# A change to a kernel

A Trainium2 kernel in Tile. Each change is traced through the code before it is run; then its result is given, and at the end why.

## The inputs

From the reference program:

~~~python
D_MODEL = 1024
BATCH = 1
SEQ = 256
DEPTH = 1
DA_HEADS = 8
DA_HEAD_DIM = 64
DA_V_DIM = 2 * DA_HEAD_DIM
DA_QK_W = DA_HEADS * 2 * DA_HEAD_DIM
DA_V_W = DA_HEADS * DA_V_DIM
Q_BLOCK = 128
DIL_PAIRS = ((128, 1), (512, 4), (2048, 16))
DIL_HEADS_PER_GROUP = 4
DIL_HEADS = DIL_HEADS_PER_GROUP * len(DIL_PAIRS)
DIL_HEAD_DIM = 64
DIL_W = DIL_HEADS * DIL_HEAD_DIM
DIL_OUT_W = DIL_HEADS_PER_GROUP * DIL_HEAD_DIM
N_BRANCH = 2
IN_COLS = 2 * DA_QK_W + DA_V_W + 3 * DIL_W + N_BRANCH * D_MODEL
ROPE_THETA = 500000.0
ROT_DIM = 16
D_FF = 2816
EPS = 1e-6
NEG = -1e30
N_META = 16
D_HY = 512
HY_GROUPS = 8
HY_SHORT = 3
HY_EMB = 33
HY_BANDS = (HY_EMB - 1) // 2
HY_FFN = 64
HY_TARGET = 1e-2
HY_DECAY_HI = 0.3
HY_DECAY_LO = 1.5
D_RG = 1024
RG_HEADS = 8
RG_HEAD_DIM = D_RG // RG_HEADS
RG_CONV = 4
RG_C = 8.0
PEER_HEADS = 8
N_KEYS = 128
N_EXPERTS = N_KEYS * N_KEYS
D_KEY = 256
D_HALF = D_KEY // 2
PEER_TOPK = 16
PEER_CHUNK = 16
D_IN = 3 * D_HY + 2 * D_RG + 2 * D_MODEL
def setup_inputs(seed=0):
    out = dict(first_inputs(seed))
    for name, value in second_inputs(seed + 1).items():
        if name != "x":
            out[name + "_2"] = value
    return out
def setup_inputs(seed=0):
    import zlib
    import numpy as np
    out = dict(_drawn_inputs(seed))
    spreads = {}
    factors = {'g_final_2': 8.287,
     'g_mix_2': 2.815,
     'b_gate_2': 7.675,
     'hy_conv_b_2': 2.895,
     'hy_b1_2': 2.889,
     'hy_freq_2': 8.0,
     'rg_gate_b_2': 27.47,
     'g_ffn_2': 30.728,
     'rg_conv_b_2': 6.03}
    for name, (base, spread) in spreads.items():
        noise = np.random.default_rng([zlib.crc32(name.encode()), seed]).standard_normal(out[name].shape)
        drawn = base * np.exp(spread * noise) if base else spread * noise
        out[name] = __import__('jax').numpy.asarray(drawn.astype(out[name].dtype))
    for name, factor in factors.items():
        out[name] = (out[name] * factor).astype(out[name].dtype)
    return out
~~~

## The kernel

This version passes the check below. Parts that the changes do not touch are left out, as marked.

~~~python
import math
from contextlib import ExitStack
from itertools import chain
import numpy as np
import concourse.bass as bass
from concourse import mybir
from concourse._compat import with_exitstack
F32 = mybir.dt.float32
F32R = mybir.dt.float32r
BF16 = mybir.dt.bfloat16
I32 = mybir.dt.int32
U32 = mybir.dt.uint32
AF = mybir.ActivationFunctionType
ALU = mybir.AluOpType
AX = mybir.AxisListType
PSUM = bass.MemoryType.PSUM
D = 1024
T = 256
META = 16
L = T + META
NFF = 22
EPS = 1e-6
NEG = -1e30
THETA = 500000.0
LAG = 4
KORD = (0, 2, 4, 6, 1, 3, 5, 7)
SWAP = list(range(8, 16)) + list(range(8)) + list(range(16, 32))
HALVES = (slice(0, 512), slice(512, 1024))
FREE_ACC, FREE_MM = ("tr", "tr", "acc", "acc"), ("tr", "tr", "mm", "mm")
DA_SCALE = 0.125
LAM_INIT = 0.8 - 0.6 * math.exp(-0.3 * 0)
TC = ((0, 91), (91, 91), (182, 90))
NF = L + 1
FC = 91
RAW, NH, NL, AHEAD = 3, 4, 4, 4
MAGIC = 12582912.0
INV2PI = float(np.float32(1.0 / (2.0 * math.pi)))
TWO_PI = 2.0 * math.pi
PI_A = float(np.float32(6.28125))
PI_B = float(np.float32(TWO_PI - 6.28125))
PI_C = float(np.float32(TWO_PI - 6.28125 - float(np.float32(TWO_PI - 6.28125))))
PRE1, PREM, PRE2, MIX, FFN = range(5)
POST1, POSTM, POST2, FINAL = range(4)
def _col_blocks(w, nk, per):
    k, c = w.shape
    a = w.reshape(nk, 128, c // (128 * per), per, 128).transpose(2, 1, 3, 0, 4)
    return a.reshape(-1, 128, 1024)
def _row_blocks(w):
    return w.reshape(-1, 128, 1024)
def _ffn_stream(w_gu, w_down):
    gu = _col_blocks(w_gu, 8, 1)
    dn = _row_blocks(w_down)
    out = []
    for j in range(NFF):
        out += [gu[j], gu[NFF + j]]
        if 0 < j < NFF - 2:
            out.append(dn[j - 1])
    out += dn[NFF - 3], dn[NFF - 2], dn[NFF - 1]
    return out
GATES_A = 2
MIX_ORDER = [(0, 0), (0, 1), (0, 2), (1, 0), (1, 1), (1, 2)]
def _stream(a):
# ... lines 63 to 65 left out
    units += [_row_blocks(va)[k] for k in KORD]
    qb, kb = _col_blocks(qa, 8, 1), _col_blocks(ka, 8, 1)
    for h in range(8):
        units += [qb[h], kb[h]]
    qb, kb = _col_blocks(qd, 8, 1), _col_blocks(kd, 8, 1)
    vb = vd.reshape(2, 4, 128, 3, 256).transpose(3, 0, 2, 1, 4).reshape(6, 128, 1024)
    gab, gbb = _col_blocks(ga, 8, 1), _col_blocks(gb, 8, 1)
    gates = [w for c in range(8) for w in (gab[c], gbb[c])]
    for n, (s, g) in enumerate(MIX_ORDER):
        units += [qb[2 * g + s], kb[2 * g + s]]
        if n == 2:
            units += list(vb) + gates[:2 * GATES_A]
# ... lines 78 to 96 left out
COLS = {}
# ... lines 98 to 100 left out
    def put(name, x):
        nonlocal n
        COLS[name] = n
        n += x.shape[1]
        parts.append(x.astype(np.float32, copy=False))
    def chan(x):
        return np.ascontiguousarray(x.reshape(-1, 128).T)
    def pad(x):
        return np.concatenate([x, np.zeros((128 - x.shape[0], x.shape[1]), np.float32)], axis=0)
# ... lines 110 to 129 left out
def _constants():
# ... lines 131 to 142 left out
    f = np.arange(NF)
    ang = 2.0 * math.pi * ((t[:, None] * f[None, :]) % (2 * L)) / (2 * L)
    fwd = np.zeros((91, 2, 3, NF), np.float32)
    dec = np.zeros((91, 3, 512), np.float32)
# ... lines 147 to 149 left out
    for i, (t0, n) in enumerate(TC):
        fwd[:n, 0, i] = np.cos(ang[t0:t0 + n])
        fwd[:n, 1, i] = np.sin(ang[t0:t0 + n])
        dec[:n, i] = decay[t0:t0 + n]
    c["dft"] = fwd
# ... lines 155 to 158 left out
    for i in range(3):
        a = ang[META:, i * FC:(i + 1) * FC].T
        ww = wf[i * FC:(i + 1) * FC, None] / (2 * L)
        inv[:, 0, i] = ww * np.cos(a)
# ... lines 163 to 167 left out
    c["zT"] = np.ascontiguousarray(z.T)
    c["iota"] = np.broadcast_to(np.arange(128, dtype=np.float32), (128, 128)).copy()
    return c
def host_layout(a):
    a = {k: np.ascontiguousarray(v) for k, v in a.items()}
    d = {}
    d["x"] = a["x"][0]
    d["pos"] = a["positions"]
    d["ws"], d["us"], d["vs"] = _stream(a)
    d["meta"] = a["meta_2"]
# ... lines 178 to 187 left out
class Stream:
    def __init__(self, nc, pool, srcs):
        self.nc, self.pool = nc, pool
        self.src = [s[i] for s in srcs for i in range(s.shape[0])]
        self.raw, self.out = {}, {}
        self.loaded = self.done = self.used = 0
        self.pool_every = 0
    def load_to(self, n):
        while self.loaded < min(n, len(self.src)):
            t = self.pool.tile([128, 1024], F32, tag="raw", name="raw", bufs=RAW)
            self.nc.sync.dma_start(t, self.src[self.loaded])
            self.raw[self.loaded] = t
            self.loaded += 1
    def split_to(self, n):
        nc = self.nc
        while self.done < min(n, len(self.src)):
# ... lines 204 to 206 left out
            h = self.pool.tile([128, 1024], F32R, tag="wh", name="wh", bufs=NH)
            lo = self.pool.tile([128, 1024], F32R, tag="wl", name="wl", bufs=NL)
# ... lines 209 to 213 left out
            self.load_to(i + 1 + RAW)
    def next(self, ahead=AHEAD):
        i = self.used
        self.used += 1
        self.split_to(i + ahead)
        return self.out.pop(i)
class Pump:
    def __init__(self):
        self.active = []
    def add(self, gen):
        self.active.append(gen)
    def step(self):
        for g in list(self.active):
            try:
                next(g)
            except StopIteration:
                self.active.remove(g)
    def drain(self):
        while self.active:
            self.step()
@with_exitstack
def body(ctx, tc, a, o, upto=99):
    nc = tc.nc
    ctx.enter_context(tc.manual_schedule())
    P0 = ctx.enter_context(tc.tile_pool(name="p0", bufs=1))
    PS = ctx.enter_context(tc.tile_pool(name="ps", bufs=1, space=PSUM))
    ws = Stream(nc, P0, [a["ws"], a["us"], a["vs"]])
    pump = Pump()
    def psum(tag):
        return PS.tile([128, 512], F32, tag=tag, name=tag, bufs={"mm": 2, "acc": 3, "od": 1, "tr": 2}[tag])
    def accs():
        return [psum("acc"), psum("acc"), psum("acc"), psum("od")]
    def cols(name, i=0, n=1):
        k = COLS[name] + i
        return col_t[:, k:k + n]
    def mm3(out, lh, ll, rh, rl, start, stop):
        nc.tensor.matmul(out, lh, rh, start=start, stop=False)
        nc.tensor.matmul(out, lh, rl, start=False, stop=False)
        nc.tensor.matmul(out, ll, rh, start=False, stop=stop)
    def gemm_w(out, w, xs, nk=8, base=0):
        h, lo = w
        for n in range(nk):
            sl = slice((base + n) * 128, (base + n + 1) * 128)
            mm3(out, h[:, sl], lo[:, sl], xs[0][n], xs[1][n], n == 0, n == nk - 1)
    def gemm_pair(outs, xs, shared=False):
        ws_ = [ws.next(), ws.next(AHEAD - 1)]
        for low in range(2):
            for n, k in enumerate(KORD):
# ... lines 262 to 270 left out
    def keep_busy(n):
        pt = psum("mm")
        for _ in range(n):
            nc.tensor.matmul(pt[:, :128], ident, ident, start=True, stop=True)
    def gemm_rows(acc, w, xh, xl, start, stop):
        h, lo = w
        for tt in range(2):
            ts_ = slice(tt * 128, tt * 128 + 128)
            for hf in range(2):
                cs = slice(hf * 512, hf * 512 + 512)
                mm3(acc[2 * tt + hf], xh[:, ts_], xl[:, ts_], h[:, cs], lo[:, cs], start, stop)
    def split(h, lo, src, eng=None):
        nc.scalar.copy(h, src)
        (eng or nc.vector).tensor_tensor(lo, src, h.bitcast(F32), op=ALU.subtract)
    xctx = ctx.enter_context(ExitStack())
    PX = xctx.enter_context(tc.tile_pool(name="px", bufs=1))
    ident = P0.tile([128, 128], F32, name="ident")
    col_t = P0.tile([128, a["cols"].shape[1]], F32, name="col_t")
    nhalf = P0.tile([128, 16], F32, name="nhalf")
    hT = P0.tile([128, 8, L], F32R, tag="hT", name="hT")
    lT = P0.tile([128, 8, L], F32R, tag="lT", name="lT")
    x = PX.tile([128, 2, D], F32, name="x")
# ... lines 293 to 300 left out
    def gain(i, pool):
        g = pool.tile([128, D], F32, tag="gain", name="gain", bufs=1)
        nc.gpsimd.dma_start(g, a["gains"][i:i + 1, :].to_broadcast([128, D]))
        return g
    xs_all = ([hT[:, k, :] for k in range(8)], [lT[:, k, :] for k in range(8)])
    xs_x = ([hT[:, k, META:L] for k in range(8)], [lT[:, k, META:L] for k in range(8)])
    def inv_root(r, s, eps):
        p, n = r.shape
        nc.gpsimd.tensor_scalar(r, s, eps, None, op0=ALU.add)
        nc.gpsimd.tensor_tensor(r, r, nhalf[:p, :n], op=ALU.pow)
    def row_sum(pool, src, p=128):
        sq = pool.tile([128, D], F32, tag="junk", name="junk", bufs=1)
        r = pool.tile([128, 1], F32, tag="rstd", name="rstd", bufs=4)
        nc.scalar.activation(sq[:p], src, AF.Square, scale=1.0 / 32.0, accum_out=r[:p])
        return r[:p]
    def finish(acc, ops):
        for n, i in ((0, 0), (0, 1), (1, 0), (1, 1), (0, 2), (0, 3), (1, 2), (1, 3)):
            (h, lo), xh, xl = ops[n]
            ts_, cs = slice(i // 2 * 128, i // 2 * 128 + 128), slice(i % 2 * 512, i % 2 * 512 + 512)
            mm3(acc[i], xh[:, ts_], xl[:, ts_], h[:, cs], lo[:, cs], False, n == 1)
    class RowNorm:
        def __init__(self, pool, src, junk, factor=1.0):
            self.src, self.sq = src, junk
            self.k, self.eps = 1.0 / (32.0 * factor), EPS / (factor * factor)
            self.ss = pool.tile([128, 2], F32, tag="ssq2", name="ssq2", bufs=4)
            self.r = pool.tile([128, 1], F32, tag="rstd", name="rstd", bufs=4)
        def half(self, hf):
            nc.scalar.activation(self.sq, self.src(hf), AF.Square, scale=self.k, accum_out=self.ss[:, hf:hf + 1])
            if hf == 0:
                nc.gpsimd.tensor_scalar(self.ss[:, :1], self.ss[:, :1], self.eps, None, op0=ALU.add)
        def root(self):
            nc.gpsimd.tensor_tensor(self.r, self.ss[:, :1], self.ss[:, 1:2], op=ALU.add)
            nc.gpsimd.tensor_tensor(self.r, self.r, nhalf[:, :1], op=ALU.pow)
            return self.r
    def close(pool, acc, g, factor, gi, tags, early=lambda n: None):
        pts = [psum(t) for t in tags]
        jk = pool.tile([128, 512], F32, tag="junk", name="junk", bufs=1)
        nx = [RowNorm(pool, lambda hf, tt=tt: x[:, tt, HALVES[hf]], jk) for tt in range(2)]
        ny = g is not None and [RowNorm(pool, lambda hf, tt=tt: acc[2 * tt + hf], jk, factor) for tt in range(2)]
        ys = [pool.tile([128, D], F32, tag="xn", name="xn", bufs=2) for tt in range(2)]
        def gained(tt):
            for hf, sl in enumerate(HALVES):
                nc.vector.tensor_tensor(ys[tt][:, sl], acc[2 * tt + hf], g[:, sl], op=ALU.mult)
        def update(tt, r):
            for sl in HALVES:
                nc.vector.scalar_tensor_tensor(x[:, tt, sl], ys[tt][:, sl], r, x[:, tt, sl], op0=ALU.mult, op1=ALU.add)
        def added(tt):
            for hf, sl in enumerate(HALVES):
                nc.vector.tensor_tensor(x[:, tt, sl], acc[2 * tt + hf], x[:, tt, sl], op=ALU.add)
        def turn(tt, r, act):
            y = ys[tt]
            nc.vector.tensor_scalar(y[:, HALVES[0]], x[:, tt, HALVES[0]], r, None, op0=ALU.mult)
            if act:
                nc.scalar.activation(y[:, HALVES[1]], x[:, tt, HALVES[1]], AF.Copy, scale=r)
            else:
                nc.vector.tensor_scalar(y[:, HALVES[1]], x[:, tt, HALVES[1]], r, None, op0=ALU.mult)
            if tt == 0:
                keep_busy(8 if acc is None else 6 if g is None else 16)
            for k in range(8):
                c = k % 2 * T + tt * 128
                nc.tensor.transpose(pts[k // 2][:, c:c + 128], y[:, k * 128:k * 128 + 128], ident)
        if g is not None:
            for hf in range(2):
                ny[0].half(hf)
            gained(0)
            update(0, ny[0].root())
            for hf in range(2):
                ny[1].half(hf)
            gained(1)
            r = ny[1].root()
        elif acc is not None:
            added(0)
        for hf in range(2):
            nx[0].half(hf)
        r0 = nx[0].root()
        if g is not None:
            update(1, r)
        elif acc is not None:
            added(1)
        nx[1].half(0)
        turn(0, r0, False)
        nx[1].half(1)
        r1 = nx[1].root()
        early(1)
        turn(1, r1, True)
        early(2)
        for k in KORD:
            c = k % 2 * T
            evac_norm(pts[k // 2][:, c:c + T], k, gi, META, T)
    def evac_norm(src, k, gi, c0, n):
        h, lo = hT[:, k, c0:c0 + n], lT[:, k, c0:c0 + n]
        g = cols("g_pre", gi * 8 + k)
        nc.scalar.activation(h, src, AF.Copy, scale=g)
        nc.vector.scalar_tensor_tensor(lo, src, g, h.bitcast(F32), op0=ALU.mult, op1=ALU.subtract)
    def norm_meta(pool, gi):
        meta = pool.tile([META, D], F32, name="meta")
        nc.gpsimd.dma_start(meta, a["meta"])
        yield
        r = row_sum(pool, meta, META)
        yield
        inv_root(r, r, EPS)
        nc.vector.tensor_scalar(meta, meta, r, None, op0=ALU.mult)
        yield
        pt = psum("tr")
        for k in range(8):
            nc.tensor.transpose(pt[:, k * META:k * META + META], meta[:, k * 128:k * 128 + 128], ident[:META, :META])
        yield
        for k in range(8):
            evac_norm(pt[:, k * META:k * META + META], k, gi, 0, META)
            if k == 3:
                yield
    def ffn(pool, gpost, gi, tags):
        acc = accs()
        hs = {}
        def down(j):
            ah, al = hs.pop(j)
            gemm_rows(acc, ws.next(), ah, al, j == 0, j == NFF - 1)
        for j in range(NFF):
            pt = psum("mm")
            if j:
                gemm_w(pt[:, :T], ws.next(), xs_x)
                gemm_w(pt[:, T:], ws.next(), xs_x)
            else:
                gemm_pair((pt[:, :T], pt[:, T:]), xs_x, True)
            s = pool.tile([128, T], F32, tag="silu", name="silu", bufs=2)
            nc.scalar.activation(s, pt[:, :T], AF.Silu)
            av = pool.tile([128, T], F32, tag="av", name="av", bufs=2)
            nc.vector.tensor_tensor(av, s, pt[:, T:], op=ALU.mult)
            ah = pool.tile([128, T], F32R, tag="ah", name="ah", bufs=3)
            al = pool.tile([128, T], F32R, tag="al", name="al", bufs=3)
            split(ah, al, av)
            hs[j] = (ah, al)
            if 0 < j < NFF - 2:
                down(j - 1)
            pump.step()
        pump.drain()
        down(NFF - 3)
        finish(acc, [(ws.next(AHEAD - n), *hs.pop(j)) for n, j in enumerate((NFF - 2, NFF - 1))])
        close(pool, acc, gpost, 0.5, gi, tags)
    def dump():
        for tt in range(2):
            nc.sync.dma_start(o[tt * 128:(tt + 1) * 128, :], x[:, tt, :])
    def range_reduce(pool, out, arg, shift, shape):
        k = pool.tile(shape, F32, tag="rr_k", name="rr_k", bufs=1)
        nc.vector.tensor_scalar(k, arg, INV2PI, shift / TWO_PI, op0=ALU.mult, op1=ALU.add)
        nc.vector.tensor_scalar(k, k, MAGIC, None, op0=ALU.add)
        nc.vector.tensor_scalar(k, k, -MAGIC, None, op0=ALU.add)
        nc.vector.scalar_tensor_tensor(out, k, -PI_A, arg, op0=ALU.mult, op1=ALU.add)
        nc.vector.scalar_tensor_tensor(out, k, -PI_B, out, op0=ALU.mult, op1=ALU.add)
        nc.vector.scalar_tensor_tensor(out, k, -PI_C, out, op0=ALU.mult, op1=ALU.add)
        if shift:
            nc.vector.tensor_scalar(out, out, shift, None, op0=ALU.add)
        nc.vector.tensor_scalar(out, out, 3.1415925, -3.1415925, op0=ALU.min, op1=ALU.max)
    mctx = ctx.enter_context(ExitStack())
    MC = mctx.enter_context(tc.tile_pool(name="mc", bufs=1))
    identb = MC.tile([128, 128], BF16, name="identb")
    masks = MC.tile([128, 3, 2, T], BF16, name="masks")
    posi = MC.tile([128, T], I32, name="posi")
    ropeC = MC.tile([128, T], F32, name="ropeC")
    ropeS = MC.tile([128, T], F32, name="ropeS")
    ones = MC.tile([64, 128], F32, name="ones")
    lprod = MC.tile([64, 2], F32, name="lprod")
    lexp = MC.tile([128, 2], F32, name="lexp")
    nlam = MC.tile([128, 1], F32, name="nlam")
    def mixer_tables(FP):
        nc.gpsimd.dma_start(identb, a["identb"])
        nc.gpsimd.dma_start(masks, a["masks"])
        nc.gpsimd.dma_start(posi, a["pos"].to_broadcast([128, T]))
        ang = FP.tile([128, T], F32, name="ang")
        nc.vector.tensor_copy(ang, posi)
        nc.vector.tensor_scalar(ang, ang, cols("inv"), None, op0=ALU.mult)
        yield
        yield
        range_reduce(FP, ropeS, ang, 0.0, [128, T])
        yield
        range_reduce(FP, ropeC, ang, math.pi / 2, [128, T])
        nc.scalar.activation(ropeS, ropeS, AF.Sin)
        nc.scalar.activation(ropeC, ropeC, AF.Sin)
        nc.vector.tensor_scalar(ropeS, ropeS, cols("sign"), None, op0=ALU.mult)
        yield
        nc.gpsimd.memset(ones, 1.0)
        nc.gpsimd.tensor_tensor(lprod, cols("lam", 0, 2)[:64], cols("lam", 2, 2)[:64], op=ALU.mult)
        yield
        lps = psum("tr")
        nc.tensor.matmul(lps[:, :2], ones, lprod, start=True, stop=True)
        yield
        nc.scalar.activation(lexp, lps[:, :2], AF.Exp)
        nc.vector.tensor_tensor(nlam, lexp[:, 1:2], lexp[:, 0:1], op=ALU.subtract)
        nc.vector.tensor_scalar(nlam, nlam, -LAM_INIT, None, op0=ALU.add)
    def first_splits(n):
        ws.pool_every = 1
        ws.split_to(n)
        ws.pool_every = 0
    with tc.tile_pool(name="ffn1", bufs=1) as FP:
        close(FP, None, None, 1.0, PRE1, FREE_ACC, first_splits)
        pump.add(mixer_tables(FP))
        ffn(FP, gain(POST1, FP), PREM, FREE_MM)
    if upto == 1:
        return dump()
    with tc.tile_pool(name="mix", bufs=1) as MP:
        va = MP.tile([128, 2, D], F32, tag="va", name="va")
        ov = MP.tile([128, 2, 8, 128], F32, name="ov")
        oaH = MP.tile([128, 8, T], F32R, name="oaH")
        oaL = MP.tile([128, 8, T], F32R, name="oaL")
        vz = MP.tile([128, 2, 12, 128], F32, name="vz")
        kdiag = [MP.tile([128, 2, T], F32, name=f"kdiag{i}") for i in range(3)]
        for t in kdiag:
            nc.gpsimd.memset(t, 0.0)
        nc.gpsimd.memset(vz, 0.0)
        kd_n = [0]
        acc = accs()
        for n, k in enumerate(KORD):
            gemm_rows(acc, ws.next(), hT[:, k, META:L], lT[:, k, META:L], n == 0, n == 7)
        for tt in range(2):
            for hf in range(2):
                sl = slice(hf * 512, hf * 512 + 512)
                if hf:
                    nc.scalar.copy(va[:, tt, sl], acc[2 * tt + hf])
                else:
                    nc.vector.tensor_copy(va[:, tt, sl], acc[2 * tt + hf])
        def qk_block(qk, i):
            pt = psum("mm")
            gemm_w(pt[:, :T], ws.next(), xs_x)
            nc.scalar.copy(qk[:, i, :], pt[:, :T])
        def qk_tile():
            return MP.tile([128, 2, T], F32, tag="qk", name="qk", bufs=3)
        def rope_pair(qk, res):
            sw = MP.tile([128, 2, T], F32, tag="sw", name="sw", bufs=2)
            kd = kdiag[kd_n[0] % 3]
            kd_n[0] += 1
            yield
            nc.vector.stream_shuffle(sw, qk, SWAP)
            yield
            nc.gpsimd.tensor_tensor(qk, qk, ropeC[:, None, :].to_broadcast([128, 2, T]), op=ALU.mult)
            nc.vector.tensor_tensor(sw, sw, ropeS[:, None, :].to_broadcast([128, 2, T]), op=ALU.mult)
            qr = MP.tile([128, T], F32, tag="qr", name="qr", bufs=2)
            nc.vector.tensor_tensor(qr, qk[:, 0], sw[:, 0], op=ALU.add)
            for c in range(2):
                ps_ = slice(c * 64, c * 64 + 64)
                nc.vector.tensor_tensor(kd[ps_, c, :], qk[ps_, 1], sw[ps_, 1], op=ALU.add)
            res.append((qr, kd))
            yield
        def scores(qr, kd, mask):
            out = []
            for qt in range(2):
                sc = psum("acc")
                if mask is not None:
                    nc.tensor.matmul(sc, identb, masks[:, mask, qt][:, None, :].to_broadcast([128, 2, T]),
                                     start=True, stop=False)
                nc.tensor.matmul(sc, qr[:, qt * 128:qt * 128 + 128], kd.rearrange("p a t -> p (a t)"),
                                 start=mask is None, stop=True)
                out.append(sc.rearrange("p (a t) -> p a t", a=2))
            return out
        def exps(sc, e, mx, nb, ls):
            for qt in range(2):
                nc.vector.tensor_reduce(mx[:, qt, :], sc[qt], axis=AX.X, op=ALU.max)
                nc.vector.tensor_scalar(nb[:, qt, :], mx[:, qt, :], -DA_SCALE, None, op0=ALU.mult)
                for c in range(2):
                    nc.scalar.activation(e[:, qt, c, :], sc[qt][:, c, :], AF.Exp, bias=nb[:, qt, c:c + 1],
                                         scale=DA_SCALE, accum_out=ls[:, qt, c:c + 1])
        def transpose4(src):
            pt = psum("tr")
            v = pt.rearrange("p (k q) -> p k q", k=2)
            for qt in range(2):
                for kc in range(2):
                    nc.tensor.transpose(v[:, kc, qt * 128:qt * 128 + 128],
                                        src[:, qt, kc * 128:kc * 128 + 128], ident)
            return v
        def diff_head(h, qk):
            res = []
            yield from rope_pair(qk, res)
            qr, kd = res[0]
            sc = scores(qr, kd, None)
            yield
            e = MP.tile([128, 2, 2, T], F32, tag="e", name="e", bufs=2)
            mx = MP.tile([128, 2, 2], F32, tag="mx", name="mx", bufs=2)
            nb = MP.tile([128, 2, 2], F32, tag="nb", name="nb", bufs=2)
            ls = MP.tile([128, 2, 2], F32, tag="ls", name="ls", bufs=2)
            exps(sc, e, mx, nb, ls)
            yield
            nc.vector.reciprocal(ls, ls)
            nc.vector.tensor_scalar(nb[:, :, 1], ls[:, :, 1], nlam, None, op0=ALU.mult)
# ... lines 583 to 589 left out
            aT = MP.tile([128, 2, T], F32, tag="aT", name="aT", bufs=2)
# ... lines 591 to 602 left out
        def subln():
            while len(heads_done) < 8:
                yield
            sq = MP.tile([128, 2, 8, 128], F32, tag="big", name="sq", bufs=1)
            ss = MP.tile([128, 2, 8], F32, name="ss")
# ... lines 608 to 617 left out
            for c in range(4):
                sl = (slice(None), c // 2, slice(4 * (c % 2), 4 * (c % 2) + 4))
                nc.gpsimd.tensor_tensor(ov[sl], ov[sl], ss[sl][:, :, None].to_broadcast([128, 4, 128]), op=ALU.mult)
                yield
            while lock[:1] != [0]:
# ... lines 623 to 644 left out
        odH = MP.tile([128, 2, T], F32R, name="odH")
        odL = MP.tile([128, 2, T], F32R, name="odL")
        dl = {}
        def dil_scores(s, g, qk):
# ... lines 649 to 654 left out
            if g == 0:
                dl[s] = (MP.tile([128, 3, 2, 2, T], F32, tag="big2", name="ed", bufs=1),
                         MP.tile([128, 3, 2, 2], F32, tag="mxd", name="mxd", bufs=2),
                         MP.tile([128, 3, 2, 2], F32, tag="nbd", name="nbd", bufs=2),
                         MP.tile([128, 3, 2, 2], F32, tag="lsd", name="lsd", bufs=2))
# ... lines 660 to 664 left out
            m = MP.tile([128, 2, 2], F32, tag="md", name="md", bufs=2)
            nc.vector.tensor_tensor(m, mx[:, 0], mx[:, 1], op=ALU.max)
            nc.vector.tensor_tensor(m, m, mx[:, 2], op=ALU.max)
            nc.vector.tensor_tensor(mx, mx, m[:, None, :, :].to_broadcast([128, 3, 2, 2]), op=ALU.subtract)
            nc.scalar.activation(mx, mx, AF.Exp, scale=DA_SCALE)
            nc.vector.tensor_tensor(ls, ls, mx, op=ALU.mult)
            nc.vector.tensor_tensor(m, ls[:, 0], ls[:, 1], op=ALU.add)
            nc.vector.tensor_tensor(m, m, ls[:, 2], op=ALU.add)
            nc.vector.reciprocal(m, m)
            nc.vector.tensor_tensor(mx, mx, m[:, None, :, :].to_broadcast([128, 3, 2, 2]), op=ALU.mult)
            for gg in range(3):
                for c in range(2):
# ... lines 677 to 686 left out
            for n in range(8):
                if 1 <= n <= 6:
                    es[n - 1] = MP.tile([128, 2, T], F32, tag="eT", name="eT", bufs=2)
# ... lines 690 to 702 left out
        def gate_blocks(c0, c1):
            if not sg:
                sg.extend(MP.tile([128, 8, T], F32, tag=t, name=f"sg_{t}") for t in ("va", "big"))
            for c in range(c0, c1):
                for i in range(2):
                    pt = psum("mm")
                    gemm_w(pt[:, :T], ws.next(), xs_x)
                    if i:
                        nc.scalar.copy(sg[i][:, c, :], pt[:, :T])
                    else:
                        nc.vector.tensor_copy(sg[i][:, c, :], pt[:, :T])
                    pump.step()
        for n, (s, g) in enumerate(MIX_ORDER):
# ... lines 716 to 721 left out
            if n == 2:
                pump.add(subln())
                for gg in range(3):
                    pt = psum("mm")
                    for kh in range(2):
                        h, lo = ws.next()
                        for tt in range(2):
                            for k in range(4):
# ... lines 730 to 746 left out
        for c in range(8):
            pt = psum("mm")
            gemm_w(pt[:, :T], ws.next(), oxs)
            nc.vector.tensor_tensor(sg[0][:, c, :], pt[:, :T], sg[0][:, c, :], op=ALU.mult)
            pump.step()
# ... lines 752 to 754 left out
        def merge_out():
            c, m = merged.pop(0)
            split(hT[:, c:c + 2, META:L], lT[:, c:c + 2, META:L], m)
        for b in range(4):
            if b % 2 == 0:
                w = ws.next()
            pt = psum("acc")
            for j in range(2):
                gemm_w(pt[:, j * T:j * T + T], w, dxs, nk=2, base=2 * (2 * (b % 2) + j))
            c = 2 * b
            m = MP.tile([128, 2, T], F32, tag="xn", name="mg", bufs=2)
# ... lines 766 to 773 left out
        for k in range(6):
            gemm_rows(acc, ws.next(), hT[:, k, META:L], lT[:, k, META:L], k == 0, False)
        finish(acc, [(ws.next(AHEAD - n), hT[:, k, META:L], lT[:, k, META:L]) for n, k in enumerate((6, 7))])
        close(MP, acc, g, 1.0, PRE2, FREE_ACC)
    mctx.close()
# ... lines 779 to 781 left out
    PH = hctx.enter_context(tc.tile_pool(name="ph", bufs=1))
    dft = PH.tile([91, 2, 3, NF], F32, name="dft")
    idft = PH.tile([91, 2, 3, T], F32, name="idft")
    spec = PH.tile([91, 2, 3, 512], F32, name="spec")
    nc.gpsimd.dma_start(dft, a["dft"])
    nc.gpsimd.dma_start(idft, a["idft"])
    cdec = PH.tile([128, 16], F32, name="cdec")
    ncd = PH.tile([128, 16], F32, name="ncd")
# ... lines 790 to 802 left out
    def filt(HP):
        decay = HP.tile([91, 3, 512], F32, name="decay")
        zT = HP.tile([33, L], F32, name="zT")
        w1 = HP.tile([33, 64], F32, name="w1")
        w2 = HP.tile([64, 64], F32, name="w2")
        w3 = HP.tile([65, 1024], F32, name="w3")
        skip = HP.tile([1, 512], F32, name="skip")
        for t, n in ((decay, "decay"), (zT, "zT"), (w1, "hy_w1"), (w2, "hy_w2"), (w3, "hy_w3"), (skip, "skip")):
            nc.gpsimd.dma_start(t, a[n])
        hd = HP.tile([65, L], F32, name="hd")
        hr = HP.tile([64, L], F32, name="hr")
        nc.gpsimd.memset(hd, 1.0)
        yield
        for n, (w, src) in enumerate(((w1, zT), (w2, hd[:64]))):
# ... lines 817 to 821 left out
            ha = HP.tile([64, L], F32, tag="ha", name="ha", bufs=1)
# ... lines 823 to 825 left out
        ks = HP.tile([91, 3, 512], F32, name="ks")
        kd = HP.tile([91, 3, 512], F32, name="kd")
        kf = HP.tile([91, 512], F32, name="kf")
        kb = HP.tile([91, 512], F32, name="kb")
# ... lines 830 to 852 left out
    with tc.tile_pool(name="ffn2", bufs=1) as FP:
        pump.add(chain(rg_decay(), norm_meta(FP, MIX), filt(FP)))
        ffn(FP, gain(POST2, FP), MIX, FREE_ACC)
    if upto == 3:
        return dump()
    with tc.tile_pool(name="b2", bufs=1) as BP:
        rxp = BP.tile([128, 8, L + 6], F32, tag="rxp", name="rxp")
        nc.gpsimd.memset(rxp, 0.0)
        xc = [BP.tile([128, 8, L], F32, name=f"xc{d}") for d in range(2)]
        rr = BP.tile([128, 8, L], F32, tag="rr", name="rr")
        ii = BP.tile([128, 8, L], F32, tag="ii", name="ii")
        aa = BP.tile([128, 8, L], F32, name="aa")
        got = {"rx": 0, "conv": 0, "hy": 0, "sig": False}
        def rg_taps(b, first):
            for d in range(2):
                out = xc[d][:, b, :]
                for j in ((0,) if first else (1, 2, 3)):
                    off = 3 - j if d == 0 else 3 + j
                    src = rxp[:, b, off:off + L]
                    w = cols("rg_w", (d * 4 + j) * 8 + b)
                    if first:
                        nc.gpsimd.tensor_scalar(out, src, w, cols("rg_b", d * 8 + b), op0=ALU.mult, op1=ALU.add)
                    else:
                        nc.vector.scalar_tensor_tensor(out, src, w, out, op0=ALU.mult, op1=ALU.add)
        def rg_conv():
            for b in range(9):
                while got["rx"] <= min(b, 7):
                    yield
                if b:
                    rg_taps(b - 1, False)
                    got["conv"] = b
                if b < 8:
                    rg_taps(b, True)
                yield
        def gate_load(d):
            gate_w = BP.tile([128, 16, 128], F32, tag="gate_w", name="gate_w")
            nc.scalar.dma_start(gate_w, a["gate_w"][:, d * 16:d * 16 + 16, :])
            return gate_w
        def gate_mm(d, gate_w, b):
            pts = []
            for g in range(2):
                pt = psum("od" if b % 2 and g else "acc")
                nc.tensor.matmul(pt[:, :L], gate_w[:, g * 8 + b, :], xc[d][:, b, :], start=True, stop=True)
                pts.append(pt)
            return pts
        def gate_out(d, pts, b):
            for g, dst in ((0, rr), (1, ii)):
                nc.scalar.activation(dst[:, b, :], pts[g][:, :L], AF.Sigmoid,
                                     bias=cols("gate_b", (d * 2 + g) * 8 + b))
        def rg_gates(d, gate_w):
            for b in range(8):
                while got["conv"] < min(b + 3, 8):
                    yield
                pts = gate_mm(d, gate_w, b)
                yield
                gate_out(d, pts, b)
# ... lines 909 to 926 left out
        def rg_scan(d, b):
            nc.vector.tensor_tensor(rr[:, b, :], rr[:, b, :], xc[d][:, b, :], op=ALU.mult)
            if d == 0:
                nc.vector.tensor_tensor_scan(xc[d][:, b, :], aa[:, b, :], rr[:, b, :], 0.0, op0=ALU.mult, op1=ALU.add)
            else:
                nc.vector.tensor_tensor_scan(xc[d][:, b, ::-1], aa[:, b, ::-1], rr[:, b, ::-1], 0.0,
                                             op0=ALU.mult, op1=ALU.add)
                nc.gpsimd.tensor_tensor(xc[0][:, b, META:], xc[0][:, b, META:], xc[1][:, b, META:], op=ALU.add)
        glg = []
        late = []
        def gate_sigmoid(b):
            t = glg[b // 8][:, b % 8, :]
            nc.scalar.activation(t, t, AF.Sigmoid, bias=cols("b_gate", b))
# ... lines 940 to 967 left out
        for b in range(8):
            if b < 2:
                pt = first[b]
            else:
                pt = psum("mm")
                ws.pool_every = 2
                gemm_w(pt[:, :L], ws.next(), xs_all)
            nc.scalar.copy(rxp[:, b, 3:3 + L], pt[:, :L])
            pump.step()
            got["rx"] = b + 1
        hyp = BP.tile([128, L + 2], F32, name="hyp0"), BP.tile([128, L + 2], F32, name="hyp1")
        for t in hyp:
            nc.gpsimd.memset(t, 0.0)
        hu = BP.tile([128, 12, L], F32, tag="hu", name="hu")
        vt = BP.tile([91, 3, 512], F32, name="vt")
        hyH = BP.tile([128, 4, T], F32R, tag="meta", name="hyH")
        hyL = BP.tile([128, 4, T], F32R, tag="gain", name="hyL")
        def hyena():
# ... lines 986 to 992 left out
            for f in range(3):
# ... lines 994 to 1001 left out
                us = BP.tile([91, 2, 512], F32, tag="junk", name="us", bufs=1)
                tmp = BP.tile([91, 2, 512], F32, tag="xn", name="tmp", bufs=2)
# ... lines 1004 to 1024 left out
        for n in range(12):
            blk = 4 + n if n < 8 else n - 8
            pt = psum("mm")
            gemm_w(pt[:, :L], ws.next(), xs_all)
            t = hyp[n % 2]
            nc.scalar.copy(t[:, 1:1 + L], pt[:, :L])
            out = hu[:, n, :]
            for j in range(3):
                w = cols("hy_w", j * 12 + blk)
                if j == 0:
                    nc.vector.tensor_scalar(out, t[:, 0:L], w, cols("hy_b", blk), op0=ALU.mult, op1=ALU.add)
                else:
                    nc.vector.scalar_tensor_tensor(out, t[:, j:j + L], w, out, op0=ALU.mult, op1=ALU.add)
            if 4 <= n < 8:
                nc.gpsimd.tensor_tensor(out, out, hu[:, n - 4, :], op=ALU.mult)
            if n == 9:
                pump.add(hyena())
            pump.step()
        for b in range(16):
            if b % 8 == 0:
                glg.append(BP.tile([128, 8, T], F32, tag="rxp" if b else "glg", name=f"glg{b // 8}"))
            pt = psum("mm")
            gemm_w(pt[:, :T], ws.next(), xs_x)
            if got["sig"]:
                nc.scalar.activation(glg[b // 8][:, b % 8, :], pt[:, :T], AF.Sigmoid, bias=cols("b_gate", b))
            else:
                nc.scalar.copy(glg[b // 8][:, b % 8, :], pt[:, :T])
                late.append(b)
            pump.step()
        while got["hy"] < 4:
            pump.step()
        ws.pool_every = 0
        while late[:1] and late[0] < 8:
            gate_sigmoid(late.pop(0))
        hxs = ([hyH[:, k, :] for k in range(4)], [hyL[:, k, :] for k in range(4)])
        th = BP.tile([128, 8, T], F32, tag="hu", name="th")
        def hy_out(i):
            pt = psum("mm")
            w = ws.next()
            for j in range(2):
                gemm_w(pt[:, j * T:j * T + T], w, hxs, nk=4, base=4 * j)
            nc.vector.tensor_tensor(th[:, 2 * i:2 * i + 2, :], pt.rearrange("p (a t) -> p a t", a=2),
                                    glg[0][:, 2 * i:2 * i + 2, :], op=ALU.mult)
        for i in range(3):
            hy_out(i)
            pump.step()
            pump.step()
        pump.drain()
        while late:
            gate_sigmoid(late.pop(0))
        yrH = BP.tile([128, 8, T], F32R, tag="rr", name="yrH")
        yrL = BP.tile([128, 8, T], F32R, tag="ii", name="yrL")
        for b in range(8):
            pt = psum("mm")
            gemm_w(pt[:, :T], ws.next(), xs_x)
            y = BP.tile([128, T], F32, tag="mg", name="yg", bufs=2)
            nc.scalar.activation(y, pt[:, :T], AF.Gelu_apprx_tanh)
            nc.vector.tensor_tensor(y, y, xc[0][:, b, META:], op=ALU.mult)
            split(yrH[:, b, :], yrL[:, b, :], y)
        hy_out(3)
        merged = []
        def merge_out():
            c, m = merged.pop(0)
            split(hT[:, c, META:L], lT[:, c, META:L], m)
        rxs = ([yrH[:, k, :] for k in range(8)], [yrL[:, k, :] for k in range(8)])
        for c in range(8):
            pt = psum("mm")
            gemm_w(pt[:, :T], ws.next(), rxs)
            m = BP.tile([128, T], F32, tag="mg", name="mg", bufs=2)
            nc.vector.tensor_tensor(m, pt[:, :T], glg[1][:, c, :], op=ALU.mult)
            nc.gpsimd.tensor_tensor(m, m, th[:, c, :], op=ALU.add)
            merged.append((c, m))
            if c:
                merge_out()
        merge_out()
        acc = accs()
        for k in range(6):
            gemm_rows(acc, ws.next(), hT[:, k, META:L], lT[:, k, META:L], k == 0, False)
        finish(acc, [(ws.next(AHEAD - n), hT[:, k, META:L], lT[:, k, META:L]) for n, k in enumerate((6, 7))])
        close(BP, acc, None, 1.0, FFN, FREE_ACC)
    hctx.close()
    if upto == 4:
        return dump()
    res = nc.dram_tensor("res", (T, D), F32, kind="Internal").ap()
    for tt in range(2):
        nc.sync.dma_start(res[tt * 128:(tt + 1) * 128, :], x[:, tt, :])
    xctx.close()
    PP = ctx.enter_context(tc.tile_pool(name="peer", bufs=1))
    DP = ctx.enter_context(tc.tile_pool(name="dp", bufs=1, space=bass.MemoryType.DRAM))
    iota = PP.tile([128, 128], F32, name="iota")
    nc.gpsimd.dma_start(iota, a["iota"])
    eT = [PP.tile([128, 3, 128], F32, name=f"eT{tt}") for tt in range(2)]
    stored = [DP.tile([128, 8 if i < 15 else 4, T], F32, name=f"act{i}") for i in range(16)]
    def experts_in(i, between=pump.step):
        pt = psum("mm")
        gemm_w(pt[:, :T], ws.next(), xs_x)
        between()
        gemm_w(pt[:, T:], ws.next(), xs_x)
        st = PP.tile([128, 2, T], F32, tag="st", name="st", bufs=2)
        last[i] = st
        nc.scalar.activation(st, pt.rearrange("p (e t) -> p e t", e=2), AF.Gelu_apprx_tanh)
        if i < 62:
            nc.scalar.dma_start(stored[i // 4][:, 2 * (i % 4):2 * (i % 4) + 2, :], st)
    last = {}
    n_in = [0]
    with tc.tile_pool(name="route", bufs=1) as RP:
        keys = RP.tile([128, 16, 128], F32, name="keys")
        nc.gpsimd.dma_start(keys, a["keys"])
        v = RP.tile([128, 2, 16, 16], F32, name="v")
        vi = RP.tile([128, 2, 16, 16], U32, name="vi")
        def top16(val, idx, src, n):
            scr = RP.tile([128, 256], F32, tag="scr", name="scr", bufs=1)
            nc.vector.max(val[:, 0:8], src)
            nc.vector.max_index(idx[:, 0:8], val[:, 0:8], src)
            nc.vector.match_replace(scr[:, :n], val[:, 0:8], src, -3.0e38)
            nc.vector.max(val[:, 8:16], scr[:, :n])
            nc.vector.max_index(idx[:, 8:16], val[:, 8:16], scr[:, :n])
        def key_scores(b, qb):
            pt = psum("acc")
            for tt in range(2):
                nc.tensor.matmul(pt[:, tt * 128:tt * 128 + 128], qb[:, tt * 128:tt * 128 + 128], keys[:, b, :],
                                 start=True, stop=True)
            yield
            for tt in range(2):
                top16(v[:, tt, b], vi[:, tt, b], pt[:, tt * 128:tt * 128 + 128], 128)
        first = [psum("mm"), psum("mm")]
        gemm_pair([pt[:, :T] for pt in first], xs_x)
        for b in range(16):
            if b < 2:
                pt = first[b]
            else:
                pt = psum("mm")
                ws.pool_every = 2
                gemm_w(pt[:, :T], ws.next(), xs_x)
            qb = RP.tile([128, T], F32, tag="qb", name="qb", bufs=2)
            nc.scalar.copy(qb, pt[:, :T])
            pump.step()
            pump.add(key_scores(b, qb))
        def route(tt):
            B4 = [128, 8, 16, 16]
            vf = RP.tile([128, 16, 16], F32, tag="vf", name="vf", bufs=1)
            nc.vector.tensor_copy(vf, vi[:, tt])
            cand = RP.tile([128, 8, 256], F32, tag="cand", name="cand")
            vv = v[:, tt].rearrange("p (h two) k -> p h two k", two=2)
            fv = vf.rearrange("p (h two) k -> p h two k", two=2)
            nc.gpsimd.tensor_tensor(cand.rearrange("p h (i j) -> p h i j", i=16),
                                    vv[:, :, 0, :, None].to_broadcast(B4),
                                    vv[:, :, 1, None, :].to_broadcast(B4), op=ALU.add)
            cs = RP.tile([128, 8, 16], F32, tag="cs", name="cs", bufs=1)
            ci = RP.tile([128, 8, 16], U32, tag="ci", name="ci", bufs=1)
            yield
            yield
            for h in range(8):
                top16(cs[:, h], ci[:, h], cand[:, h], 256)
                yield
            ee = RP.tile([128, 3, 8, 16], F32, tag="ee", name="ee", bufs=1)
            ex = RP.tile([128, 8, 16], F32, tag="ex", name="ex", bufs=1)
            nc.vector.tensor_tensor(ex, cs, cs[:, :, 0:1].to_broadcast([128, 8, 16]), op=ALU.subtract)
            nc.scalar.activation(ex, ex, AF.Exp)
            pos = RP.tile([128, 2, 8, 16], F32, tag="pos", name="pos", bufs=1)
            cf = RP.tile([128, 8, 16], F32, tag="cf", name="cf", bufs=1)
            nc.vector.tensor_copy(cf, ci)
            nc.vector.tensor_scalar(pos[:, 0], cf, 1.0 / 16.0, -7.5 / 16.0, op0=ALU.mult, op1=ALU.add)
            nc.vector.tensor_scalar(pos[:, 0], pos[:, 0], MAGIC, None, op0=ALU.add)
            nc.vector.tensor_scalar(pos[:, 0], pos[:, 0], -MAGIC, None, op0=ALU.add)
            nc.vector.scalar_tensor_tensor(pos[:, 1], pos[:, 0], -16.0, cf, op0=ALU.mult, op1=ALU.add)
            sm = RP.tile([128, 8], F32, tag="sm", name="sm", bufs=1)
            nc.vector.tensor_reduce(sm, ex, axis=AX.X, op=ALU.add)
            nc.vector.reciprocal(sm, sm)
            nc.vector.tensor_tensor(ee[:, 2], ex, sm[:, :, None].to_broadcast([128, 8, 16]), op=ALU.mult)
            yield
            for p in range(2):
                oh = RP.tile([128, 8, 16, 16], F32, tag="oh", name="oh")
                nc.vector.tensor_tensor(oh, pos[:, p, :, :, None].to_broadcast(B4),
                                        iota[:, None, None, :16].to_broadcast(B4), op=ALU.is_equal)
                yield
                nc.gpsimd.tensor_tensor(oh, oh, fv[:, :, p, None, :].to_broadcast(B4), op=ALU.mult)
                yield
                yield
                nc.vector.tensor_reduce(ee[:, p], oh, axis=AX.X, op=ALU.add)
                yield
            pt = psum("tr")
            for n in range(3):
                nc.tensor.transpose(pt[:, n * 128:n * 128 + 128], ee[:, n].rearrange("p h k -> p (h k)"), ident)
            yield
            nc.scalar.copy(eT[tt], pt[:, :384].rearrange("p (n t) -> p n t", n=3))
        def route_all():
            yield
            for tt in range(2):
                yield from route(tt)
        pump.add(route_all())
        while pump.active:
            experts_in(n_in[0])
            n_in[0] += 1
            pump.step()
        ws.pool_every = 0
    with tc.tile_pool(name="dense", bufs=1) as GP:
        gd = GP.tile([128, 128, T], F32, name="gd")
        wp = GP.tile([128, 2, 128], F32R, name="wp")
        def weights_dense():
            ohs = {}
            for t in range(T + LAG):
                if t < T:
                    tt, tl = divmod(t, 128)
                    if tl == 0:
                        split(wp[:, 0], wp[:, 1], eT[tt][:, 2])
                    o1 = GP.tile([128, 128], F32R, tag="oh1", name="oh1", bufs=5)
                    oh = GP.tile([128, 2, 128], F32R, tag="ow", name="oh2", bufs=6)
                    nc.gpsimd.tensor_scalar(o1, iota, eT[tt][:, 0, tl:tl + 1], None, op0=ALU.is_equal)
                    nc.vector.scalar_tensor_tensor(oh, iota[:, None, :].to_broadcast([128, 2, 128]),
                                                   eT[tt][:, 1, tl:tl + 1],
                                                   wp[:, :, tl:tl + 1].bitcast(F32).to_broadcast([128, 2, 128]),
                                                   op0=ALU.is_equal, op1=ALU.mult)
                    ohs[t] = (o1, oh)
                u = t - LAG
                if u >= 0:
                    if u % 2 == 0:
                        pt = psum("acc")
                    o1, oh = ohs.pop(u)
                    nc.tensor.matmul(pt[:, u % 2 * T:u % 2 * T + T], o1, oh.rearrange("p n e -> p (n e)"),
                                     start=True, stop=True)
                    if u % 2 == 1:
                        v = pt.rearrange("p (t n e) -> p n e t", t=2, n=2)
                        g = gd[:, :, u - 1:u + 1]
                        nc.scalar.copy(g, v[:, 1])
                        nc.vector.tensor_tensor(g, v[:, 0], g, op=ALU.add)
                yield
        pump.add(weights_dense())
        ws.pool_every = 4
        left = 128 - 2 * n_in[0]
        total = T + LAG
        busy = left - 4
        def paced(i):
            for _ in range(min(i + 1, busy) * total // busy - min(i, busy) * total // busy):
                pump.step()
        sv = {}
        def fetch(b):
            if b < 16:
                sv[b] = P0.tile([128, 8, T], F32, tag="lT" if b % 2 else "hT", name="sv")
                nc.gpsimd.dma_start(sv[b][:, :8 if b < 15 else 4, :], stored[b])
        order = list(range(124, 128)) + list(range(124))
        def act_split(n):
            e = order[n]
            src = last[e // 2] if e >= 124 else sv[e // 8][:, e % 8 - e % 2:e % 8 - e % 2 + 2, :]
            if e % 2 == 0:
                nc.gpsimd.tensor_tensor(src, src, gd[:, e:e + 2, :], op=ALU.mult)
            ah = GP.tile([128, T], F32R, tag="ow", name="ah", bufs=6)
            al = GP.tile([128, T], F32R, tag="ow", name="al", bufs=6)
            split(ah, al, src[:, e % 2])
            if e % 8 == 7 and e < 120:
                fetch(e // 8 + 2)
            return ah, al
        for i in range(left // 2):
            experts_in(n_in[0] + i, lambda: paced(2 * i))
            paced(2 * i + 1)
            if i == left // 2 - 2:
                pump.drain()
                ws.pool_every = 0
                nxt = [act_split(0), act_split(1)]
        fetch(0)
        fetch(1)
        acc = accs()
        for n in range(126):
            nxt.append(act_split(n + 2))
            ah, al = nxt.pop(0)
            gemm_rows(acc, ws.next(), ah, al, n == 0, False)
        gf = P0.tile([128, D], F32, tag="raw", name="gf", bufs=RAW)
        nc.scalar.dma_start(gf, a["gains"][FINAL:FINAL + 1, :].to_broadcast([128, D]))
        x2 = [P0.tile([128, D], F32, tag="raw", name="x2", bufs=RAW) for tt in range(2)]
        for tt in range(2):
            nc.scalar.dma_start(x2[tt], res[tt * 128:(tt + 1) * 128, :])
        finish(acc, [(ws.next(), *nxt[n]) for n in range(2)])
        jk = P0.tile([128, 1024], F32, tag="wh", name="jk", bufs=NH)
        ys = [P0.tile([128, D], F32, tag="wl", name="ys", bufs=NL) for tt in range(2)]
        rs = [None, None]
        def scaled(tt, hf):
            y = ys[tt][:, HALVES[hf]]
            if hf:
                nc.scalar.activation(y, y, AF.Copy, scale=rs[tt])
            else:
                nc.vector.tensor_scalar(y, y, rs[tt], None, op0=ALU.mult)
            (nc.scalar if tt and hf else nc.sync).dma_start(o[tt * 128:tt * 128 + 128, HALVES[hf]], y)
# ... lines 1307 to 1319 left out
def kernel(**inputs):
# ... lines 1321 to 1324 left out
    data = host_layout({k: np.asarray(v) for k, v in inputs.items()})
    arrays, args = {}, {}
    for name, v in data.items():
        arrays[f"in_{name}_dram"] = v
        args[name] = nc.dram_tensor(f"in_{name}_dram", v.shape, mybir.dt.from_np(v.dtype), kind="ExternalInput").ap()
    out = nc.dram_tensor("out_0_dram", (T, D), F32, kind="ExternalOutput").ap()
# ... lines 1331 to 1335 left out
~~~

## The check

Each version is built for the chip and then run in the instruction-level simulator with its race detector on. The run must end, and the outputs must be finite and agree with the reference within bounds. A version can fail by a data race, a semaphore race, a deadlock, NaN or inf, wrong values, a read of memory that it has not written, or a refusal by the build. The simulator fills memory that was never written with NaN and refuses most reads of bytes that still belong to an earlier tile. Tile gives a tile its slot at its first write; tiles of one tag take their slots in the order in which the code first writes them, while other ready work may be reordered; a deadlock over slots is found when the kernel is built.

## Change 1, to the kernel above

~~~diff
--- before.py
+++ after.py
@@ -463,10 +463,12 @@
     lexp = MC.tile([128, 2], F32, name="lexp")
     nlam = MC.tile([128, 1], F32, name="nlam")
     def mixer_tables(FP):
+        nc.gpsimd.dma_start(posi, a["pos"].to_broadcast([128, T]))
+        ang = FP.tile([128, T], F32, name="ang")
+        yield
+        yield
         nc.gpsimd.dma_start(identb, a["identb"])
         nc.gpsimd.dma_start(masks, a["masks"])
-        nc.gpsimd.dma_start(posi, a["pos"].to_broadcast([128, T]))
-        ang = FP.tile([128, T], F32, name="ang")
         nc.vector.tensor_copy(ang, posi)
         nc.vector.tensor_scalar(ang, ang, cols("inv"), None, op0=ALU.mult)
         yield
@@ -493,7 +495,9 @@
         ws.pool_every = 0
     with tc.tile_pool(name="ffn1", bufs=1) as FP:
         close(FP, None, None, 1.0, PRE1, FREE_ACC, first_splits)
-        pump.add(mixer_tables(FP))
+        tables = mixer_tables(FP)
+        next(tables)
+        pump.add(tables)
         ffn(FP, gain(POST1, FP), PREM, FREE_MM)
     if upto == 1:
         return dump()
@@ -1112,7 +1116,6 @@
     PP = ctx.enter_context(tc.tile_pool(name="peer", bufs=1))
     DP = ctx.enter_context(tc.tile_pool(name="dp", bufs=1, space=bass.MemoryType.DRAM))
     iota = PP.tile([128, 128], F32, name="iota")
-    nc.gpsimd.dma_start(iota, a["iota"])
     eT = [PP.tile([128, 3, 128], F32, name=f"eT{tt}") for tt in range(2)]
     stored = [DP.tile([128, 8 if i < 15 else 4, T], F32, name=f"act{i}") for i in range(16)]
     def experts_in(i, between=pump.step):
@@ -1130,6 +1133,7 @@
     with tc.tile_pool(name="route", bufs=1) as RP:
         keys = RP.tile([128, 16, 128], F32, name="keys")
         nc.gpsimd.dma_start(keys, a["keys"])
+        nc.gpsimd.dma_start(iota, a["iota"])
         v = RP.tile([128, 2, 16, 16], F32, name="v")
         vi = RP.tile([128, 2, 16, 16], U32, name="vi")
         def top16(val, idx, src, n):
@@ -1140,6 +1144,7 @@
             nc.vector.max(val[:, 8:16], scr[:, :n])
             nc.vector.max_index(idx[:, 8:16], val[:, 8:16], scr[:, :n])
         def key_scores(b, qb):
+            yield
             pt = psum("acc")
             for tt in range(2):
                 nc.tensor.matmul(pt[:, tt * 128:tt * 128 + 128], qb[:, tt * 128:tt * 128 + 128], keys[:, b, :],
@@ -1156,7 +1161,7 @@
                 pt = psum("mm")
                 ws.pool_every = 2
                 gemm_w(pt[:, :T], ws.next(), xs_x)
-            qb = RP.tile([128, T], F32, tag="qb", name="qb", bufs=2)
+            qb = RP.tile([128, T], F32, tag="qb", name="qb", bufs=3)
             nc.scalar.copy(qb, pt[:, :T])
             pump.step()
             pump.add(key_scores(b, qb))
@@ -1209,6 +1214,7 @@
             yield
             nc.scalar.copy(eT[tt], pt[:, :384].rearrange("p (n t) -> p n t", n=3))
         def route_all():
+            yield
             yield
             for tt in range(2):
                 yield from route(tt)
~~~

### Trace

1. The diff, hunk by hunk.
   - `mixer_tables`: the `posi` DMA and `ang = FP.tile` come first, then two new yields, then the `identb` and `masks` DMAs and `tensor_copy(ang, posi)`.
   - ffn1: `next(tables)` runs before `pump.add(tables)`.
   - Peer: the `iota` DMA moves behind the `keys` DMA, inside pool `route`.
   - `key_scores`: a leading yield, delaying its PSUM "acc" tile and its read of `qb`.
   - Tag `qb`: bufs 2 to 3, [128, 256] F32.
   - `route_all`: one more leading yield.

2. Mixer tables. `next(tables)` issues the `posi` DMA and stops at yield 1. The step at j=0 reaches yield 2. The step at j=1 issues `identb`, `masks`, the copy into `ang` and the multiply by `cols("inv")`. Is `posi` written before `tensor_copy(ang, posi)`? Yes: its DMA is traced earlier, and Tile orders the copy after completion. `ang` is only named at the first step and takes its slot at the copy. Nothing reads it sooner.

3. Does the generator still finish before its results are used? It has eight yields: two new, two before `ropeS`, then one each after `ropeS`, `ropeC` with its activations, `lprod`, and `lps`. One is consumed by `next`, so the steps at j=0 to 7 finish it, well inside 22 steps. `lps = psum("tr")` is therefore freed by `nlam`'s chain before `close` takes "tr" after `pump.drain()`. The masks and `identb` are first read in the mix pool.

4. The gpsimd queue now holds the `posi` DMA, then the gain DMA (an argument evaluated after `next`), then later `identb` and `masks`. These have separate destinations, and the Trainium skill's DMA page says two DMAs are not ordered by sharing a queue. No pair depends on such an order, because each reader waits for its own transfer.

5. `iota`. Who reads it before the new write? `is_equal` in `route` (`iota[:, None, None, :16]`) and then `o1` and `oh` in `weights_dense`. All are traced after `nc.gpsimd.dma_start(iota, ...)`, since `route_all` is added after the 16-trip loop. It is a PP tile first written while `route` is open. `eT` and `st`, also in PP, are first written there as well, so the pool serves such writes. The DMA is DRAM to SBUF with matching [128, 128] F32.

6. `qb` by hand. At trip b the copy into `qb(b)` comes first, then `pump.step()`, then `pump.add`. Generator b meets its leading yield at step b+1, its matmul at step b+2, and `top16` at step b+3.
   - b=0: `qb(0)` is slot 0, `qb(1)` slot 1, and `qb(2)` slot 2 is written before the step that reads `qb(0)`.
   - b=3: `qb(3)` needs slot 0, whose last reader was issued at step 2.
   - b=15: slot 0, whose previous owner `qb(12)` was read at step 14.
   Would the scalar copy wait on a matmul issued behind it? With three slots it never does; the matmul always precedes.

7. PSUM "acc", three slots. In step s, generator s-3 runs first (`top16`), then s-2 takes a tile. Two tiles alternate, the older one having its readers already issued. Each tile has two closed matmuls on disjoint columns with start and stop, so no sum depends on an earlier one. The vector reads follow by Tile's dependency.

8. Is `vi` complete when `route(0)` copies it? After trip 15, generator 13 has its matmul, 14 is at its leading yield, and 15 is unstarted.
   - Step A: 13 does `top16`, 14 its matmul, 15 yields; `route_all` meets yield 1.
   - Step B: 14 does `top16`, 15 its matmul; `route_all` meets yield 2.
   - Step C: 15 does `top16`, then `route_all`, later in the list, enters `route(0)`.
   The added yield in `route_all` matches the one in `key_scores`; all 16 blocks are traced first.

9. Expert counts. `route` yields 20 times: 2, 8, 1, 8, 1. `route_all` needs 43 steps instead of 42, so the while loop runs 22 trips instead of 21. Then `left` = 84, `busy` = 80, `total` = 260. The experts run 22 to 63. The pacing reaches 260 steps at index 79 (i=39). At i=40, expert pair 62 has just been made, the pump drains, and `act_split(0)` reads `last[62]` and finished `gd`. Pair 63 follows before `act_split(2)`. Stream consumption stays in index order; `pool_every` concerns lines of `split_to` left out.

10. Space: the only growth is 1 KiB in `route`, whose printed tiles come to about 38 KiB, before `gd` exists. The dense pool is unchanged.

11. Weighing: no step leaves an open fault. The riskiest access is the delayed read of `qb` in `key_scores`, closed by `bufs=3`; next is the copy of `vi`, closed by the second yield in `route_all`. The forecast is that the version passes.

Verdict before the run: it passes the check (chance of passing: 95 in 100).

### Result

The version passed the check.

## Why change 1 passed

A near version read memory that it had not written, or went out of bounds:

~~~text
RuntimeError: Attempt to read data for sbuf tensor vi_10040 (id: 1267) accessed memory that's potentially conflicting with
  - sg_va_3744 (line 705, id: 539)
  - idft_5290 (line 784, id: 701)
~~~

From that version to this one:

~~~diff
--- before.py
+++ after.py
@@ -464,8 +464,10 @@
     nlam = MC.tile([128, 1], F32, name="nlam")
     def mixer_tables(FP):
+        nc.gpsimd.dma_start(posi, a["pos"].to_broadcast([128, T]))
+        ang = FP.tile([128, T], F32, name="ang")
+        yield
+        yield
         nc.gpsimd.dma_start(identb, a["identb"])
         nc.gpsimd.dma_start(masks, a["masks"])
-        nc.gpsimd.dma_start(posi, a["pos"].to_broadcast([128, T]))
-        ang = FP.tile([128, T], F32, name="ang")
         nc.vector.tensor_copy(ang, posi)
         nc.vector.tensor_scalar(ang, ang, cols("inv"), None, op0=ALU.mult)
@@ -494,5 +496,7 @@
     with tc.tile_pool(name="ffn1", bufs=1) as FP:
         close(FP, None, None, 1.0, PRE1, FREE_ACC, first_splits)
-        pump.add(mixer_tables(FP))
+        tables = mixer_tables(FP)
+        next(tables)
+        pump.add(tables)
         ffn(FP, gain(POST1, FP), PREM, FREE_MM)
     if upto == 1:
@@ -1212,4 +1216,5 @@
         def route_all():
             yield
+            yield
             for tt in range(2):
                 yield from route(tt)
~~~

The weak point is the code order of `top16` against `nc.vector.tensor_copy(vf, vi[:, tt])`. The new leading yield in `key_scores` moves each `top16` one step later. `key_scores(15, qb)` is added after the sixteenth step, yields at the next, issues its matmuls at the second and `top16` at the third. `route_all` sits behind it in the pump's list. With two yields it also enters `route(0)` at the third step, after that `top16`, so all 16 blocks of `vi[:, 0]` are written before the copy.

The near version has one yield and enters `route(0)` at the second step. Block 14 is then written; `vi[:, 0, 15]`, 16 words per partition, is not. The message names `vi_10040` and a potential conflict with the earlier tiles `sg_va` and `idft`; the reading instruction is likely that copy. `cand` would read the unwritten block 15 of `v` as well; no message shows it.

The rule comes from the code and the language's dependency tracking: a write traced after a read cannot feed it, and no semaphore repairs that. The kernel before the change had neither extra yield: block 15 reached `top16` at the second step, and the single yield of `route_all` matched.

The trace in hindsight. The forecast was right. Step 8 decided it: it follows generators 13, 14 and 15 through steps A, B and C and places block 15's `top16` before `route(0)`. The recount agrees: 8 yields in `mixer_tables`, 20 in `route`, 43 steps for `route_all`, 22 trips, `left` = 84, `busy` = 80, `total` = 260, and 38,432 bytes per partition for the printed `route` tiles. Step 9's remark on `pool_every` touches left-out lines of `split_to`, and nothing rests on it. The pass settles for the build that three `qb` slots suffice and for the simulator that `gd` is complete when `act_split(0)` reads it; no run on the chip is shown.

To carry over. When a yield is added to a pumped producer, count steps for the last producer added and check that the consumer's first read is still traced after that producer's write, with the pump's list order deciding ties.
